# A change to a kernel

A Trainium2 kernel in Tile for eight cores. Each change is traced through the code before it is run; then its result is given, and at the end why.

## The inputs

From the reference program:

~~~python
D_MODEL = 1024
BATCH = 1
SEQ = 256
DEPTH = 2
CTX_LEN = 256
GRID_W = 64
HEAD_DIM = 64
N_MOD = 9
D_FF = 2816
EPS = 1e-6
NEG_INF = -1e30
NA_HEADS = 4
NA_WIN_H_MAX = 8
NA_WIN_W = 16
NA_QCB = 16
NA_KCB = 32
NA_WIDTH = NA_HEADS * HEAD_DIM
POOL_WINDOWS = (2, 4, 8, 16)
POOL_GROUPS = 4
POOL_WIDTH = 256
POOL_GC = POOL_WIDTH // POOL_GROUPS
GQA_Q_HEADS = 8
GQA_KV_HEADS = 2
GQA_GROUP = GQA_Q_HEADS // GQA_KV_HEADS
GQA_QB = 128
GQA_Q_WIDTH = GQA_Q_HEADS * HEAD_DIM
GQA_KV_WIDTH = GQA_KV_HEADS * HEAD_DIM
ROPE_THETA = 10000.0
OFF_A_Q = 0
OFF_A_K = OFF_A_Q + NA_WIDTH
OFF_A_V = OFF_A_K + NA_WIDTH
OFF_B_U = OFF_A_V + NA_WIDTH
OFF_C_Q = OFF_B_U + POOL_WIDTH
OFF_C_K = OFF_C_Q + GQA_Q_WIDTH
OFF_C_V = OFF_C_K + GQA_KV_WIDTH
D_IN = OFF_C_V + GQA_KV_WIDTH
D_MIX = NA_WIDTH + POOL_WIDTH + GQA_Q_WIDTH
kernel_name = 'hybrid_na_pool_gqa_macaron_dit'
_drawn_inputs = setup_float32
def setup_float32(seed: int = 0) -> dict:
    key = jax.random.key(0)
    ks = jax.random.split(key, 20)
    nrm = jax.random.normal
    f32 = jnp.float32
    return {
        'x': nrm(ks[0], (BATCH, SEQ, D_MODEL), f32),
        'c': nrm(ks[1], (BATCH, D_MODEL), f32),
        'ctx': nrm(ks[2], (BATCH, CTX_LEN, D_MODEL), f32),
        'c_ctx': nrm(ks[3], (D_MODEL,), f32),
        'w_ada': nrm(ks[4], (DEPTH, D_MODEL, N_MOD * D_MODEL), f32) * D_MODEL ** -0.5,
        'b_ada': nrm(ks[5], (DEPTH, N_MOD * D_MODEL), f32) * 0.02,
        'norm_g': 1.0 + 0.05 * nrm(ks[6], (DEPTH, 3, D_MODEL), f32),
        'ffn1_up': nrm(ks[7], (DEPTH, D_MODEL, 2 * D_FF), f32) * D_MODEL ** -0.5,
        'ffn1_down': nrm(ks[8], (DEPTH, D_FF, D_MODEL), f32) * D_FF ** -0.5,
        'ffn2_up': nrm(ks[9], (DEPTH, D_MODEL, 2 * D_FF), f32) * D_MODEL ** -0.5,
        'ffn2_down': nrm(ks[10], (DEPTH, D_FF, D_MODEL), f32) * D_FF ** -0.5,
        'w_in': nrm(ks[11], (DEPTH, D_MODEL, D_IN), f32) * D_MODEL ** -0.5,
        'w_out': nrm(ks[12], (DEPTH, D_MIX, D_MODEL), f32) * D_MIX ** -0.5,
        'na_rpb': nrm(ks[13], (DEPTH, NA_HEADS, 2 * NA_WIN_H_MAX - 1, 2 * NA_WIN_W - 1), f32) * 0.1,
        'pool_w': nrm(ks[14], (DEPTH, POOL_GROUPS, POOL_GC, POOL_GC), f32) * POOL_GC ** -0.5,
        'pool_scale': 1.0 + 0.1 * nrm(ks[15], (DEPTH, POOL_WIDTH), f32),
        'q_norm_g': 1.0 + 0.05 * nrm(ks[16], (DEPTH, HEAD_DIM), f32),
        'k_norm_g': 1.0 + 0.05 * nrm(ks[17], (DEPTH, HEAD_DIM), f32),
        'final_g': 1.0 + 0.05 * nrm(ks[18], (D_MODEL,), f32),
    }
def setup_float32(seed=0):
    import zlib
    import numpy as np
    out = dict(_drawn_inputs(seed))
    spreads = {}
    factors = {'na_rpb': 8.0, 'q_norm_g': 8.0, 'k_norm_g': 8.0}
    for name, (base, spread) in spreads.items():
        noise = np.random.default_rng([zlib.crc32(name.encode()), seed]).standard_normal(out[name].shape)
        drawn = base * np.exp(spread * noise) if base else spread * noise
        out[name] = __import__('jax').numpy.asarray(drawn.astype(out[name].dtype))
    for name, factor in factors.items():
        out[name] = (out[name] * factor).astype(out[name].dtype)
    return out
def setup_inputs():
    return {k: jnp.asarray(v).astype(jnp.bfloat16) for k, v in setup_float32(0).items()}
~~~

## The kernel

This version passes the check below. Parts that the changes do not touch are left out, as marked.

~~~python
import numpy as np
import concourse.bass as bass
from concourse import mybir
BF = mybir.dt.bfloat16
F32 = mybir.dt.float32
FH = mybir.dt.float16
ALU = mybir.AluOpType
ACTF = mybir.ActivationFunctionType
AXX = mybir.AxisListType.X
AX8 = ("core_a", "core_b", "hbm")
AX4 = ("core_a", "core_b")
GROUPS = [list(range(8))]
EPS = 1e-6
def input_shard_spec():
    return {
        "c": (None, AX8),
        "c_ctx": (AX8,),
        "w_ada": (None, AX8, None),
        "ffn1_down": (None, AX8, None),
        "ffn2_down": (None, AX8, None),
        "w_in": (None, AX8, None),
        "w_out": (None, None, AX8),
# ... lines 23 to 27 left out
def _bf16(a):
    import ml_dtypes
    return np.ascontiguousarray(a, dtype=np.float32).astype(ml_dtypes.bfloat16)
def _tables():
# ... lines 32 to 46 left out
    m = np.tile(m[None, :, None, :], (2, 1, 4, 1)).reshape(128, 256)
# ... lines 48 to 57 left out
    for r in range(8):
# ... lines 59 to 62 left out
        M = np.zeros((n, n), np.float32)
# ... lines 64 to 70 left out
def kernel(tc, ins, outs):
    nc = tc.nc
    out = outs[0]
    T = _tables()
# ... lines 75 to 78 left out
    wk = es.enter_context(tc.sbuf_pool(name="wk", bufs=2))
    pp = es.enter_context(tc.psum_pool(name="pp", bufs=2))
    def ps(tag="ms", dt=F32):
        return pp.tile([128, 512] if dt == F32 else [128, 1024], dt, name=tag, tag=tag, bufs={"up": 4, "dn": 2, "ms": 2}[tag])
    V, S, G, PE, SY = nc.vector, nc.scalar, nc.gpsimd, nc.tensor, nc.sync
# ... lines 84 to 97 left out
    for l in range(2):
        for i in range(3):
            for s in (0, 1):
# ... lines 101 to 106 left out
                hg[l, i, s] = cp.tile([128, 8, 258], FH, name=f"hg{l}{i}{s}")
                st[l, i, s] = cp.tile([128, 256], BF, name=f"st{l}{i}{s}")
        for i in (0, 2):
            for s in (0, 1):
# ... lines 111 to 115 left out
                ar[l, i, s] = cp.tile([128, 8, 256], FH, name=f"ar{l}{i}{s}")
        for s in (0, 1):
# ... lines 118 to 122 left out
            oa[l, s] = cp.tile([128, 8, 256], FH, name=f"oa{l}{s}")
    mr = [cp.tile([128, 8, n], F32, name=f"mr{j}") for j, n in enumerate((32, 6, 8, 18))]
    sh = [cp.tile([128, 8, 2], FH, name=f"sh{l}") for l in range(2)]
    wi = [cp.tile([128, 8, 448], BF, name=f"wi{l}") for l in range(2)]
    fo = ar[0, 0, 1]
    fs = cp.tile([128, 2, 8], F32, name="fs")
# ... lines 129 to 133 left out
    def bcast(dst, src, **kw):
        s_ = next(semi)
        inc = cc.remote_dma_broadcast_einops(dst, src, remote_sem=s_, **kw)
        cc.wait_inc(s_, inc, acquire=[dst])
# ... lines 138 to 140 left out
    WINDOW = 7000
    DEP = mybir.DependencyInfo(mybir.DependencyClass.Sync, mybir.DependencyReason.DATA)
    def mm(*a, **kw):
        st_["pe"] = PE.matmul(*a, **kw)
    def wl1(out_, in_, mark):
# ... lines 146 to 150 left out
        if mark is not None:
            tc.add_manual_dep(i_.ins, mark.ins.name, DEP, reason="pace")
            if n < 600:
                return
            if len(paced) >= 4:
                tc.add_manual_dep(i_.ins, paced[-4][0].ins.name, DEP, reason="pace")
# ... lines 157 to 159 left out
        for prev, m in reversed(paced):
            a += m
            if a > WINDOW:
                tc.add_manual_dep(i_.ins, prev.ins.name, DEP, reason="pace")
                break
        paced.append((i_, n))
    def warm(n):
        p_ = ps()
        for _ in range(n):
            mm(p_[:, 0:400], lhsT=cb[:, 0:128], rhs=cb[:, 0:400], start=True, stop=True)
    def wl(out_, in_):
        if st_["now"]:
            wl1(out_, in_, None)
        else:
            lq.append((out_, in_))
    def tick(n=1):
        ptick(2)
        if st_["now"]:
            return
        while n > 0 and lq:
            o_, i_ = lq.pop(0)
            if callable(o_):
                o_()
                continue
            wl1(o_, i_, st_["pe"])
            n -= 1 if o_.shape[0] * o_.shape[-1] > 128 * 256 else 0.34
    pq = []
    def ptick(n=1):
        while n > 0 and pq:
            pq.pop(0)()
            n -= 1
    def later(f):
        lq.append((f, None))
    def flush():
        while lq:
            tick(1)
    mhalf = cp.tile([128, 1], F32, name="mhalf")
    V.memset(mhalf[:], -0.5)
    tl = wk.tile([128, 1], F32, name="tl", bufs=1)
    S.activation(out=tl[:], in_=mhalf[:], func=ACTF.Tanh)
    cb = cp.tile([128, 656], BF, name="cb")
    SY.dma_start(out=cb[:, 0:400], in_=cb_d[:, 0:400])
    xf = {}
    def load_xf(s, f):
        xf[s] = wk.tile([128, 2, 1024], BF, name=f"xf{s}", tag="arsend", bufs=2)
        for a in range(2):
            f(out=xf[s][:, a, :], in_=ins["ctx" if s else "x"][0, a * 128:a * 128 + 128, :])
    load_xf(1, SY.dma_start)
    crow = cp.tile([128, 2], BF, name="crow")
    SY.dma_start(out=crow[:, 0:1], in_=ins["c"][0].unsqueeze(1))
    SY.dma_start(out=crow[:, 1:2], in_=ins["c_ctx"][:].unsqueeze(1))
    wada = [wp.tile([128, 9216], BF, name=f"wada{l}", tag="wada", bufs=1) for l in range(2)]
    SY.dma_start(out=wada[0][:, 0:2048], in_=ins["w_ada"][0, :, 0:2048])
    eye, anti, ones, sel, msk = cb[:, 0:128], cb[:, 128:256], cb[:, 256:384], cb[:, 384:400], cb[:, 400:656]
    ch = cp.tile([128, 256], FH, name="ch")
    eyeh, onesh = ch[:, 0:128], ch[:, 128:256]
    brow = cp.tile([128, 2, 128], BF, name="brow")
    V.memset(brow[:], 0.0)
    grow = cp.tile([128, 128], BF, name="grow")
    V.memset(grow[:], 0.0)
    grow2 = cp.tile([128, 128], BF, name="grow2")
# ... lines 221 to 225 left out
    def load_xin(s):
        xin[s] = wk.tile([128, 2, 128], BF, name=f"xin{s}", tag="qkn", bufs=2)
        wl(xin[s][:], ins["ctx" if s else "x"][0][:, bass.ds(pid * 128, 128)].rearrange("(a p) f -> p a f", p=128))
    V.tensor_copy(eyeh, eye)
    V.tensor_copy(onesh, ones)
    up, dn, wo, wraw = {}, {}, {}, {}
    def load_up(l, i):
        t = wp.tile([128, 8, 704], BF, name=f"up{l}{i}", tag="up", bufs=2)
        src = ins["ffn1_up" if i == 0 else "ffn2_up"]
        for b, k in [(b, k) for b in (0, 1) for k in (0, 2, 4, 6)] if (l, i) == (0, 0) else [(b, k) for k in (0, 2, 4, 6) for b in (0, 1)]:
            if (l, i, b, k) == (0, 0, 1, 0):
                load_xf(0, lambda out, in_: wl(out, in_))
            wl(t[:, k:k + 2, b * 352:b * 352 + 352],
               src[l, k * 128:k * 128 + 256, bass.ds(pid * 352 + b * 2816, 352)].rearrange("(k p) f -> p k f", p=128))
        up[l, i] = t
    def load_dn(l, i):
        t = wp.tile([128, 3, 1024], BF, name=f"dn{l}{i}", tag="dn", bufs=2)
        src = ins["ffn1_down" if i == 0 else "ffn2_down"]
        for j in range(2):
            wl(t[:, j, :], src[l, j * 128:j * 128 + 128, :])
        wl(t[0:96, 2, :], src[l, 256:352, :])
        dn[l, i] = t
    def load_win(l):
        wraw[l] = wk.tile([128, 1792], BF, name="wraw", tag="wraw", bufs=1)
        wl(wraw[l][:, 0:1024], ins["w_in"][l, :, 0:1024])
        wl(wraw[l][:, 1024:1792], ins["w_in"][l, :, 1024:1792])
    def load_ada(l, a, b, n):
        w = (b - a) // n
        for q in range(n):
            wl(wada[l][:, a + q * w:a + q * w + w], ins["w_ada"][l, :, a + q * w:a + q * w + w])
    def stage_win(l):
        w = wraw[l]
        sg = wk.tile([128, 8, 448], BF, name="wsg", tag="wsg", bufs=1)
# ... lines 259 to 270 left out
    def send_win(l, sg):
        ptick(99)
        bcast(wi[l][:], sg[:], rearrange="R p S f -> S p R f")
    def load_wo(l):
        t = wp.tile([128, 8, 2, 128], BF, name=f"wo{l}", tag="wo", bufs=2)
        src = ins["w_out"]
        for x_ in range(2):
            wl(t[0:64, :, x_, :], src[l, 512:1024, :].rearrange("(r p) d -> p r d", p=64))
        t2 = t[64:128].rearrange("p (g h) x d -> p g h x d", h=2)
        oas = src[l, 0:256, :].rearrange("(g p) d -> p g d", p=64)
        obs = src[l, 256:512, :].rearrange("(g p) d -> p g d", p=64)
        for h_ in range(2):
            wl(t2[:, :, h_, h_, :], oas)
            wl(t2[:, :, h_, 1 - h_, :], obs)
        wo[l] = t
    C, X = 1, 0
    th = wk.tile([128, 2], F32, name="cth")
    S.activation(out=th[:], in_=crow[:], func=ACTF.Tanh, scale=0.5)
    sc2 = cp.tile([128, 2], F32, name="sc2")
    V.scalar_tensor_tensor(out=sc2[:], in0=th[:], scalar=1.0, in1=crow[:], op0=ALU.add, op1=ALU.mult)
    scb = cp.tile([128, 2], FH, name="scb")
    V.tensor_scalar(out=scb[:], in0=sc2[:], scalar1=0.5, scalar2=None, op0=ALU.mult)
    mod = [cp.tile([128, 9, 2], F32, name=f"mod{l}") for l in range(2)]
    gs = [cp.tile([128, 3, 2], F32, name=f"gs{l}") for l in range(2)]
    ggs = {}
    gT = cp.tile([128, 16], F32, name="gT")
    bT = [cp.tile([128, 72], F32, name=f"bT{l}") for l in range(2)]
    h = [cp.tile([128, 256], F32, name=f"h{s}") for s in range(2)]
    ssend = {}
    HALF = ((1, 1, 0), (1, 2, 0))
    for l in range(2):
        for i in range(3):
            for s in range(2):
                if (l, i, s) in hg and (l, i) != (0, 0):
                    ssend[l, i, s] = cp.tile([128, 258], FH, name=f"ss{l}{i}{s}")
                    z_ = 129 if (l, i, s) in HALF else 257
                    V.memset(ssend[l, i, s][:, z_:z_ + 1], 0.0)
    e2 = cp.tile([2, 2, 128], BF, name="e2")
    V.tensor_copy(e2[:], cb[0:2, 0:2].unsqueeze(2).to_broadcast([2, 2, 128]))
    def prep_b(l):
        p_ = ps(dt=BF)
        PE.transpose(p_[:, 0:128], brow[:, l, :], eye)
        V.tensor_copy(bT[l][:], p_[:, 0:72])
    gF = cp.tile([128, 8], F32, name="gF")
    def prep_g():
        p_ = ps(dt=BF)
        PE.transpose(p_[:, 0:128], grow[:], eye)
        V.tensor_copy(gT[:, 0:6], p_[:, 0:6])
        V.tensor_copy(gF[:], p_[:, 8:16])
    ms0, xT = {}, {}
    def x_sq(s):
        m_ = wk.tile([128, 2], F32, name="xms", bufs=2)
        for a in range(2):
            S.activation(out=wada[0][:, s * 1024:s * 1024 + 1024], in_=xf[s][:, a, :], func=ACTF.Square, accum_out=m_[:, a:a + 1])
        ms0[s] = m_
    def x_rstd(s):
        ms = wk.tile([128, 2], F32, name="ms", bufs=2)
        V.tensor_scalar(out=ms[:], in0=ms0[s][:], scalar1=1.0 / 1024, scalar2=EPS, op0=ALU.mult, op1=ALU.add)
        rc = wk.tile([128, 2], F32, name="rc", bufs=2)
        G.tensor_tensor(out=rc[:], in0=ms[:], in1=mhalf[:].to_broadcast([128, 2]), op=ALU.pow)
        rcs[0, 0, s] = (rc, None)
    def x_T(s):
        xT[s] = [ps("dn", BF), ps("dn", BF)]
        for k in range(8):
            for a in range(2):
                PE.transpose(xT[s][k // 4][:, (k % 4) * 256 + a * 128:(k % 4) * 256 + a * 128 + 128], xf[s][:, a, k * 128:k * 128 + 128], eye)
    mF = cp.tile([128, 8, 2, 2], F32, name="mF")
    gsF = cp.tile([128, 8, 2], F32, name="gsF")
    def x_mods():
        V.tensor_reduce(out=mF[:].rearrange("p j m s -> p (j m s)"), in_=mr[0][:].rearrange("p r f -> p f r"), axis=AXX, op=ALU.add)
        V.scalar_tensor_tensor(out=gsF[:], in0=mF[:, :, 1, :], scalar=1.0, in1=gF[:].unsqueeze(2).to_broadcast([128, 8, 2]), op0=ALU.add, op1=ALU.mult)
    def x_G(s, vs):
        for k in range(8):
            o_, i_ = hg[0, 0, s][:, k, 0:256], xT[s][k // 4][:, (k % 4) * 256:(k % 4) * 256 + 256]
            if k in vs:
                V.tensor_scalar(out=o_, in0=i_, scalar1=gsF[:, k, s:s + 1], scalar2=None, op0=ALU.mult)
            else:
                S.activation(out=o_, in_=i_, func=ACTF.Copy, scale=gsF[:, k, s:s + 1])
        G.tensor_copy(hg[0, 0, s][:, :, 256:257], mF[:, :, 0, s:s + 1])
    def prep_vecs2():
        p_ = ps(dt=BF)
        PE.transpose(p_[:, 0:128], grow2[:], eye)
        V.tensor_copy(gT[:, 6:10], p_[:, 6:10])
    def prep_x(s):
        p_ = ps(dt=BF)
        for a in range(2):
            PE.transpose(p_[:, a * 128:a * 128 + 128], xin[s][:, a, :], eye)
        S.copy(h[s][:], p_[:, 0:256])
    def mods(l, m0, m1, dst):
        n = m1 - m0
        p_ = ps("up")
# ... lines 362 to 366 left out
        snd = wk.tile([128, 8, n * 2], F32, name=f"msnd_{n}", bufs=1)
# ... lines 368 to 375 left out
    def mods_in(l, m0, m1, dst):
        V.tensor_reduce(out=mod[l][:, m0:m1, :].rearrange("p m s -> p (m s)"), in_=dst[:].rearrange("p r f -> p f r"), axis=AXX, op=ALU.add)
    def mod_vecs(l, i0, i1):
        n = i1 - i0
        V.scalar_tensor_tensor(out=gs[l][:, i0:i1, :], in0=mod[l][:].rearrange("p (i m) s -> p i m s", m=3)[:, i0:i1, 1, :], scalar=1.0,
                               in1=gT[:, l * 3 + i0:l * 3 + i1].unsqueeze(2).to_broadcast([128, n, 2]), op0=ALU.add, op1=ALU.mult)
        for i in range(i0, i1):
            for s in range(2):
                if (l, i, s) in ssend:
                    z_ = 128 if (l, i, s) in HALF else 256
                    G.tensor_copy(ssend[l, i, s][:, z_:z_ + 1], mod[l][:, 3 * i, s:s + 1])
    def gate(l, m):
        G.tensor_scalar(out=mod[l][:, m, :], in0=mod[l][:, m, :], scalar1=0.25, scalar2=None, op0=ALU.mult)
    nxt = lambda l, i: (l, i + 1) if i < 2 else (l + 1, 0)
    def pre_h(l, i, s):
        l2, i2 = nxt(l, i)
        gg = cp.tile([128, 1], F32, name=f"gg{l}{i}{s}")
        g2 = gs[l2][:, i2, s:s + 1] if l2 < 2 else gT[:, 6:7]
        G.tensor_tensor(out=gg[:], in0=mod[l][:, 3 * i + 2, s:s + 1], in1=g2, op=ALU.mult)
        hG = wk.tile([128, 256], F32, name=f"hG{s}", bufs=1)
        V.tensor_scalar(out=hG[:], in0=h[s][:], scalar1=g2, scalar2=None, op0=ALU.mult)
        ggs[l, i, s] = (gg, hG)
    sqs = {}
    def stats_sq(l, i, s):
        sqs[l, i, s] = wk.tile([128, 256], BF, name="sq")
        S.activation(out=sqs[l, i, s][:], in_=h[s][:], func=ACTF.Square)
    def STAT(l, i, s):
        sq = sqs[l, i, s]
        p_ = ps()
        mm(p_[0:16, 0:256], lhsT=sel, rhs=sq[:], start=True, stop=True)
        ss_ = wk.tile([16, 256], BF, name="stsend", bufs=3)
        S.copy(ss_[:], p_[0:16, 0:256])
        bcast(st[l, i, s][:], ss_[:], repeat="R p f -> S (R p) f")
    def upd_h(l, i, s, p_):
        l2, i2 = nxt(l, i)
        gg, hG = ggs[l, i, s]
        if l2 < 2:
            sd = ssend[l2, i2, s]
            V.scalar_tensor_tensor(out=sd[:, 0:256], in0=p_[:, 0:256], scalar=gg[:], in1=hG[:], op0=ALU.mult, op1=ALU.add)
            bcast(hg[l2, i2, s][:], sd[:], repeat="R p f -> S p R f")
        V.scalar_tensor_tensor(out=h[s][:], in0=p_[:, 0:256], scalar=mod[l][:, 3 * i + 2, s:s + 1], in1=h[s][:], op0=ALU.mult, op1=ALU.add)
        if l2 < 2:
            stats_sq(l2, i2, s)
    def first_h(s):
        sd = ssend[0, 0, s]
        V.tensor_scalar(out=sd[:, 0:256], in0=h[s][:], scalar1=gs[0][:, 0, s:s + 1], scalar2=None, op0=ALU.mult)
        bcast(hg[0, 0, s][:], sd[:], repeat="R p f -> S p R f")
    rcs, Rs = {}, {}
    def rstd_col(l, i, s):
        pc = ps()
        for t in range(2):
            mm(pc[:, t:t + 1], lhsT=st[l, i, s][:, t * 128:t * 128 + 128], rhs=ones[:, 0:1], start=True, stop=True)
        ms = wk.tile([128, 2], F32, name="ms", bufs=2)
        V.tensor_scalar(out=ms[:], in0=pc[:, 0:2], scalar1=1.0 / 1024, scalar2=EPS, op0=ALU.mult, op1=ALU.add)
        rc = wk.tile([128, 2], F32, name="rc", bufs=2)
        G.tensor_tensor(out=rc[:], in0=ms[:], in1=mhalf[:].to_broadcast([128, 2]), op=ALU.pow)
        rcs[l, i, s] = (rc, None)
    def rstd_dg(l, i, s):
        rc = rcs[l, i, s][0]
        dg = wk.tile([128, 2, 128], FH, name="dg", bufs=2)
        for t in range(2):
            V.tensor_scalar(out=dg[:, t, :], in0=eyeh, scalar1=rc[:, t:t + 1], scalar2=None, op0=ALU.mult)
        rcs[l, i, s] = (rc, dg)
    def rstd_row(l, i, s):
        rc, dg = rcs[l, i, s]
        p_ = ps()
        mm(p_[:, 0:256], lhsT=onesh, rhs=dg[:].rearrange("p t c -> p (t c)"), start=True, stop=True)
        R = wk.tile([128, 256], F32, name="Rt", bufs=2)
        S.copy(R[:], p_[:, 0:256])
        Rs[l, i, s] = R
    hids, upst, dnst = {}, {}, {}
    def U(l, i, s, t, part):
        w = 128 if t < 2 else 96
        x_ = hg[l, i, s]
        W = up[l, i]
        if t == 0 and part == 0:
            hids[l, i, s] = wk.tile([128, 3, 256], FH, name="hid", bufs=2)
        p_ = ps("up")
        off = 352 * part + t * 128
        for k in range(8):
            mm(p_[0:w, 0:257], lhsT=W[:, k, off:off + w], rhs=x_[:, k, 0:257], start=(k == 0), stop=(k == 7))
        upst[l, i, s, t, part] = p_
        tick()
    zcs = {}
    def Ea(l, i, s, t):
        w = 128 if t < 2 else 96
        pa = upst[l, i, s, t, 0]
        za = wk.tile([128, 256], FH, name="za")
        zc = wk.tile([128, 256], FH, name="zc")
        th = wk.tile([128, 256], FH, name="th")
        ba = wk.tile([128, 1], F32, name="ba", bufs=3)
        V.tensor_copy(ba[0:w], pa[0:w, 256:257])
        V.tensor_tensor(out=za[0:w], in0=pa[0:w, 0:256], in1=Rs[l, i, s][0:w], op=ALU.mult)
        S.activation(out=zc[0:w], in_=za[0:w], func=ACTF.Identity, bias=ba[0:w])
        S.activation(out=th[0:w], in_=zc[0:w], func=ACTF.Tanh, scale=0.5)
        zcs[l, i, s, t] = (zc, th)
    def Eb(l, i, s, t):
        w = 128 if t < 2 else 96
        pb = upst[l, i, s, t, 1]
        zb = wk.tile([128, 256], FH, name="zb")
        V.tensor_tensor(out=zb[0:w], in0=pb[0:w, 0:256], in1=Rs[l, i, s][0:w], op=ALU.mult)
        zcs[l, i, s, t] += (zb,)
    def Ew(l, i, s, t):
        w = 128 if t < 2 else 96
        pb = upst[l, i, s, t, 1]
        zc, th, zb = zcs[l, i, s, t]
        ww = wk.tile([128, 256], FH, name="ww")
        V.scalar_tensor_tensor(out=ww[0:w], in0=zb[0:w], scalar=pb[0:w, 256:257], in1=zc[0:w], op0=ALU.add, op1=ALU.mult)
        zcs[l, i, s, t] = (th, ww)
    def Eh(l, i, s, t):
        w = 128 if t < 2 else 96
        th, ww = zcs[l, i, s, t]
        V.scalar_tensor_tensor(out=hids[l, i, s][0:w, t, :], in0=th[0:w], scalar=1.0, in1=ww[0:w], op0=ALU.add, op1=ALU.mult)
    def U0(l, i, s):
        U(l, i, s, 0, 0)
        if (l, i, s) not in rcs:
            rstd_col(l, i, s)
        U(l, i, s, 0, 1)
    def U1(l, i, s):
        U(l, i, s, 1, 0)
        rstd_dg(l, i, s)
        rstd_row(l, i, s)
        Ea(l, i, s, 0)
        Eb(l, i, s, 0)
        Ea(l, i, s, 1)
        U(l, i, s, 1, 1)
    def U2(l, i, s):
        Ew(l, i, s, 0)
        Eb(l, i, s, 1)
        Eh(l, i, s, 0)
        U(l, i, s, 2, 0)
        Ea(l, i, s, 2)
        Ew(l, i, s, 1)
        Eh(l, i, s, 1)
        U(l, i, s, 2, 1)
    def U3(l, i, s):
        Eb(l, i, s, 2)
        Ew(l, i, s, 2)
        Eh(l, i, s, 2)
    def dmm(l, i, s, p_, j, t):
        w = 128 if t < 2 else 96
        o_ = (j % 2) * 256
        mm(p_[:, o_:o_ + 256], lhsT=dn[l, i][0:w, t, j * 128:j * 128 + 128], rhs=hids[l, i, s][0:w, t, :],
                  start=(t == 0 and j % 2 == 0), stop=(t == 2), skip_group_check=True)
    def D1(l, i, s):
        pl = [ps("up"), ps("up"), ps("dn"), ps("dn")]
        dnst[l, i, s] = pl
        for t in range(2):
            for j in range(8):
                dmm(l, i, s, pl[j // 2], j, t)
            tick()
    def D2(l, i, s):
        pl = dnst[l, i, s]
        sd = wk.tile([128, 8, 256], FH, name="arsend", tag="arsend", bufs=2)
        for j in range(8):
            dmm(l, i, s, pl[j // 2], j, 2)
            if j % 2:
                b = j // 2
                (S.copy if b != 1 else V.tensor_copy)(sd[:, 2 * b:2 * b + 2, :].rearrange("p j f -> p (j f)"), pl[b][:])
        bcast(ar[l, i, s][:], sd[:], rearrange="R p S f -> S p R f")
        tick()
    def SUM(l, i, s):
        p_ = ps()
        for r in range(8):
            mm(p_[:, 0:256], lhsT=eyeh, rhs=ar[l, i, s][:, r, :], start=(r == 0), stop=(r == 7))
        tick()
        upd_h(l, i, s, p_)
    gq = cp.tile([128, 2, 2, 64], BF, name="gq")
    tabc = [cp.tile([128, 2, 2, 64], F32, name=f"tabc{l}") for l in range(2)]
    tabs = [cp.tile([128, 2, 2, 64], F32, name=f"tabs{l}") for l in range(2)]
    gcx = [cp.tile([128, 2, 64], F32, name=f"gcx{l}") for l in range(2)]
    biasm = [cp.tile([128, 256], BF, name=f"biasm{l}") for l in range(2)]
    poolw = cp.tile([64, 2, 64], BF, name="poolw")
    pmt = cp.tile([128, 2, 128], FH, name="pmt")
    rope = wk.tile([128, 2, 2, 64], F32, name="rope", bufs=1)
    def mixer_loads():
        wl(cb[:, 400:656], cb_d[:, 400:656])
        wl(grow2[6:7, :], ins["final_g"][:].unsqueeze(0))
        wl(grow2[8:10, 0:64], ins["pool_scale"][:, :])
        wl(rope[:], rope_d[:, :, :, :])
        for j, nm in ((0, "q_norm_g"), (1, "k_norm_g")):
            wl(gq[:, :, j, :], ins[nm][:, :].unsqueeze(0).to_broadcast([128, 2, 64]))
        wl(poolw[:], ins["pool_w"][:, 0, :, :].rearrange("l c d -> c l d"))
        wl(pmt[:], pm_d[bass.ds(pid, 1), :, :, :].rearrange("a p s t -> p (a s) t"))
        for l in range(2):
            base = ins["na_rpb"][l, 0, :, :]
            for q in range(2):
                off = l * 465 + (7 - q) * 31 + 15 - 63 - (pid % 2) * 62
                wl(biasm[l][q * 64:q * 64 + 64, :].rearrange("p (r c) -> p r c", c=64),
                   bass.AP(base.tensor, off, [[1, 64], [31, 4], [1, 64]]))
    def consts_v(l):
        for j in range(2):
            V.tensor_scalar(out=gcx[l][:, j, :], in0=gq[:, l, j, :], scalar1=0.125 if j == 0 else 1.0, scalar2=None, op0=ALU.mult)
    def consts_g(l):
        def tt(o_, a, b, op):
            pq.append(lambda: G.tensor_tensor(out=o_, in0=a, in1=b, op=op))
        f = lambda ap, y: ap.rearrange("p (x y c) -> p x y c", y=2, c=16)[:, :, y, :]
        for t in range(2):
            tt(tabc[l][:, t], rope[:, 0, t, :].unsqueeze(1).to_broadcast([128, 2, 64]), gcx[l][:], ALU.mult)
            for j in range(2):
                for x_ in range(2):
                    tt(f(tabs[l][:, t, j, :], x_), f(rope[:, 1, t, :], x_), f(gcx[l][:, j, :], 1 - x_), ALU.mult)
        tt(biasm[l][:], biasm[l][:], msk, ALU.add)
    biasB = {}
    def win_bias(l):
        p_ = ps()
        for k in range(8):
            mm(p_[0:2, 0:320], lhsT=sh[l][:, k, :], rhs=wi[l][:, k, 0:320], start=(k == 0), stop=(k == 7))
        for s in (C, X):
            t = wk.tile([128, 320], F32, name=f"biasB{s}", bufs=1)
            biasB[l, s] = t
        hl = wk.tile([2, 2, 320], BF, name="biasHL", tag="arsend", bufs=2)
        V.tensor_copy(hl[:, 0, :], p_[0:2, 0:320])
        V.tensor_tensor(out=hl[:, 1, :], in0=p_[0:2, 0:320], in1=hl[:, 0, :], op=ALU.subtract)
        return hl
    def win_bias2(l, hl):
        for s in (C, X):
            p_ = ps()
            mm(p_[:, 0:320], lhsT=e2[:, s, :], rhs=hl[:, 0, :], start=True, stop=False)
            mm(p_[:, 0:320], lhsT=e2[:, s, :], rhs=hl[:, 1, :], start=False, stop=True)
            S.copy(biasB[l, s][:], p_[:, 0:320])
    need_q = lambda l, s: not (l == 1 and s == 1)
    kcT, kaT, qcT, qaT, vv, qkn, oss = {}, {}, {}, {}, {}, {}, {}
    ppl = {}
    xts = {}
    def P0t(l, s, t, col=True):
        if s == 1 and t == 0:
            kcT[l] = wk.tile([64, 512], FH, name="kcT", bufs=1)
            kaT[l] = wk.tile([64, 512], FH, name="kaT", bufs=1)
        c0, c1 = (0, 320) if need_q(l, s) else (64, 256)
        if t == 0 and col:
            rstd_col(l, 1, s)
        p_ = ps("up")
        for k in range(8):
            mm(p_[:, c0:c1], lhsT=(HH[1, t][:, k, 0:128] if (l, 1, s) in HALF else hg[l, 1, s][:, k, t * 128:t * 128 + 128]), rhs=wi[l][:, k, c0:c1], start=(k == 0), stop=(k == 7))
        tick()
        ppl[l, s, t] = p_
    def XT(l, s, t):
        j0 = 0 if need_q(l, s) else 1
        if t == 0:
            xts[l, s] = (wk.tile([128, 2, 2, 64], F32, name="xt", bufs=2), wk.tile([128, 2, 2], F32, name="rq"))
        xt, rq = xts[l, s]
        rc = rcs[l, 1, s][0]
        V.scalar_tensor_tensor(out=xt[:, t, j0:2].rearrange("p a c -> p (a c)"), in0=ppl[l, s, t][:, j0 * 64:128], scalar=rc[:, t:t + 1], in1=biasB[l, s][:, j0 * 64:128], op0=ALU.mult, op1=ALU.add)
        sq = wk.tile([128, 2, 64], BF, name="sqk", bufs=2)
        for j in range(j0, 2):
            S.activation(out=sq[:, j, :], in_=xt[:, t, j, :], func=ACTF.Square, scale=0.125, accum_out=rq[:, t, j:j + 1])
    def RQ(l, s, t):
        xt, rq = xts[l, s]
        j0 = 0 if need_q(l, s) else 1
        G.tensor_scalar(out=rq[:, t, j0:2], in0=rq[:, t, j0:2], scalar1=EPS, scalar2=None, op0=ALU.add)
        G.tensor_tensor(out=rq[:, t, j0:2], in0=rq[:, t, j0:2], in1=mhalf[:].to_broadcast([128, 2 - j0]), op=ALU.pow)
    qkA = {}
    def AR(l, s):
        xt, rq = xts[l, s]
        j0 = 0 if need_q(l, s) else 1
        x4 = xt[:].rearrange("p t j c -> p (t j) c")
        A = wk.tile([128, 4, 64], F32, name="ropeA", bufs=1)
        A4 = A[:].rearrange("p (t j) c -> p t j c", j=2)
        if s == 0:
            V.tensor_tensor(out=A[:], in0=x4, in1=tabc[l][:].rearrange("p t j c -> p (t j) c"), op=ALU.mult)
            B = wk.tile([128, 4, 64], F32, name="ropeB", bufs=1)
            f = lambda ap, yy: ap.rearrange("p a (x y c) -> p (a x) y c", y=2, c=16)[:, :, yy, :]
            for y in range(2):
                V.tensor_tensor(out=f(B[:], y), in0=f(x4, 1 - y), in1=f(tabs[l][:].rearrange("p t j c -> p (t j) c"), y), op=ALU.mult)
            V.tensor_tensor(out=A[:], in0=A[:], in1=B[:], op=ALU.add)
        else:
            V.tensor_tensor(out=A4[:, :, j0:2, :], in0=xt[:, :, j0:2, :], in1=gcx[l][:, j0:2, :].unsqueeze(1).to_broadcast([128, 2, 2 - j0, 64]), op=ALU.mult)
        qkA[l, s] = (A, rq)
    def P0w(l, s):
        A, rq = qkA[l, s]
        j0 = 0 if need_q(l, s) else 1
        qk = wk.tile([128, 4, 64], FH, name="qkn", tag="qkn", bufs=2)
        q4 = lambda t: t[:].rearrange("p (t j) c -> p t j c", j=2)[:, :, j0:2, :]
        V.tensor_tensor(out=q4(qk), in0=q4(A), in1=rq[:, :, j0:2].unsqueeze(3).to_broadcast([128, 2, 2 - j0, 64]), op=ALU.mult)
        qkn[l, s] = qk
    def VV(l, s):
        rc = rcs[l, 1, s][0]
        vv[l, s] = wk.tile([128, 2, 192], FH, name=f"vu{s}")
        c1 = 320 if need_q(l, s) else 256
        for t in range(2):
            V.scalar_tensor_tensor(out=vv[l, s][:, t, 0:c1 - 128], in0=ppl[l, s, t][:, 128:c1], scalar=rc[:, t:t + 1], in1=biasB[l, s][:, 128:c1], op0=ALU.mult, op1=ALU.add)
    def PK(l, s):
        p_ = ps("up")
        if (l, 1, s) in HALF:
            for a, n in ((0, 129), (1, 128)):
                for k in range(8):
                    mm(p_[:, a * 130:a * 130 + n], lhsT=wi[l][:, k, 320:448], rhs=HH[1, a][:, k, 0:n], start=(k == 0), stop=(k == 7))
        else:
            for k in range(8):
                mm(p_[:, 0:257], lhsT=wi[l][:, k, 320:448], rhs=hg[l, 1, s][:, k, 0:257], start=(k == 0), stop=(k == 7))
        ppl[l, s, 2] = p_
        tick()
    def PKv(l, s):
        p_ = ppl[l, s, 2]
        z = wk.tile([128, 256], F32, name="zqk", tag="zqk", bufs=1)
        bq = wk.tile([128, 1], F32, name="bq")
        if (l, 1, s) in HALF:
            V.tensor_tensor(out=z[:].rearrange("p (a c) -> p a c", a=2), in0=p_[:, 0:260].rearrange("p (a c) -> p a c", a=2)[:, :, 0:128],
                            in1=Rs[l, 1, s][:].rearrange("p (a c) -> p a c", a=2), op=ALU.mult)
            V.tensor_copy(bq[:], p_[:, 128:129])
        else:
            V.tensor_tensor(out=z[:], in0=p_[:, 0:256], in1=Rs[l, 1, s][:], op=ALU.mult)
            V.tensor_copy(bq[:], p_[:, 256:257])
        S.activation(out=kaT[l][:, s * 256:s * 256 + 256], in_=z[64:128, :], func=ACTF.Identity, bias=bq[64:128])
        if need_q(l, s):
            qaT[l, s] = wk.tile([64, 128], FH, name=f"qaT{s}")
            V.tensor_scalar(out=qaT[l, s][:], in0=z[0:64, bass.ds(myh, 128)], scalar1=bq[0:64], scalar2=0.125, op0=ALU.add, op1=ALU.mult)
    def TR(l, s):
        qk = qkn[l, s]
        p_ = ps("ms", FH)
        for j in (1, 0):
            for t in range(2):
                if j == 0 and not need_q(l, s):
                    continue
                PE.transpose(p_[0:64, (j * 2 + t) * 128:(j * 2 + t) * 128 + 128], qk[:, 2 * t + j, :], eyeh)
        S.copy(kcT[l][:, s * 256:s * 256 + 256], p_[0:64, 256:512])
        if need_q(l, s):
            qcT[l, s] = wk.tile([64, 256], FH, name=f"qcT{s}")
            V.tensor_copy(qcT[l, s][:], p_[0:64, 0:256])
    Pst = {}
    def SC(l, s, u):
        k0 = 0 if s == 0 else 256
        nk = 512 - k0
        if (l, s) not in oss:
            oss[l, s] = wk.tile([128, 256], FH, name="osend", bufs=2)
        sp = ps("dn" if (s == 1 and u == 2) else "up")
        if u < 2:
            mm(sp[:, 0:nk], lhsT=qcT[l, s][:, u * 128:u * 128 + 128], rhs=kcT[l][:, k0:512], start=True, stop=True)
        else:
            mm(sp[:, 0:nk], lhsT=qaT[l, s][:], rhs=kaT[l][:, k0:512], start=True, stop=(s == 1))
            if s == 0:
                mm(sp[:, 0:256], lhsT=anti, rhs=biasm[l][:], start=False, stop=True)
        nm = wk.tile([128, 1], F32, name="nm", bufs=3)
        tick()
        Pst[l, s, u] = (sp, nm, nk)
    def SX(l, s, u):
        sp, nm, nk = Pst[l, s, u]
        V.tensor_reduce(out=nm[:], in_=sp[:, 0:nk], axis=AXX, op=ALU.max, negate=True)
        P = wk.tile([128, 512], FH, name="P", bufs=3)
        sm = wk.tile([128, 1], F32, name="sm", bufs=3)
        S.activation(out=P[:, 0:nk], in_=sp[:, 0:nk], func=ACTF.Exp, bias=nm[:], accum_out=sm[:])
        Pst[l, s, u] = (P, sm, nk)
    def SN(l, s, u):
        P, sm, nk = Pst[l, s, u]
        V.reciprocal(out=sm[:], in_=sm[:])
        V.tensor_scalar(out=P[:, 0:nk], in0=P[:, 0:nk], scalar1=sm[:], scalar2=None, op0=ALU.mult)
        Pst[l, s, u] = P
    def TP(l, s, u):
        nt = 4 if s == 0 else 2
        P = Pst[l, s, u]
        tp = ps("dn", FH)
        for t in range(nt):
            PE.transpose(tp[:, t * 128:t * 128 + 128], P[:, t * 128:t * 128 + 128], eyeh)
        PT = wk.tile([128, 4, 128], FH, name="PT", bufs=2)
        S.copy(PT[:, 0:nt, :].rearrange("p a b -> p (a b)"), tp[:, 0:nt * 128])
        Pst[l, s, u] = PT
    def PV(l, s, u):
        nt = 4 if s == 0 else 2
        PT = Pst[l, s, u]
        os_ = oss[l, s]
        op = ps()
        for t in range(nt):
            kt = t + (0 if s == 0 else 2)
            vu = vv[l, 0 if kt < 2 else 1]
            vo = 0 if u < 2 else 64
            mm(op[0:64, 0:128], lhsT=vu[:, kt % 2, vo:vo + 64], rhs=PT[:, t, :], start=(t == 0), stop=(t == nt - 1))
        if u < 2:
            S.copy(os_[0:64, u * 128:u * 128 + 128], op[0:64, 0:128])
        else:
            V.tensor_copy(os_[64:128, bass.ds(myh, 128)], op[0:64, 0:128])
    def POOL(l, s):
        yp = ps()
        for t in range(2):
            mm(yp[0:64, 0:128], lhsT=vv[l, s][:, t, 128:192], rhs=pmt[:, t, :], start=(t == 0), stop=(t == 1))
        y = wk.tile([64, 128], FH, name="ypool")
        S.copy(y[:], yp[0:64, 0:128])
        Pst[l, s, 3] = y
    def POOL2(l, s):
        if (l, s) not in oss:
            oss[l, s] = wk.tile([128, 256], FH, name="osend", bufs=2)
        zp = ps()
        mm(zp[0:64, 0:128], lhsT=poolw[:, l, :], rhs=Pst[l, s, 3][:], start=True, stop=True)
        V.tensor_scalar(out=oss[l, s][64:128, bass.ds(oth, 128)], in0=zp[0:64, 0:128], scalar1=gT[0:64, 8 + l:9 + l], scalar2=None, op0=ALU.mult)
    def OSEND(l, s):
        bcast(oa[l, s][:], oss[l, s][:], repeat="R p f -> S p R f")
    def WO(l, s):
        p_ = ps()
        for hh in range(2):
            for r in range(8):
                mm(p_[:, hh * 128:hh * 128 + 128], lhsT=wo[l][:, r, hh, :], rhs=oa[l, s][:, r, hh * 128:hh * 128 + 128], start=(r == 0), stop=(r == 7))
        tick()
        upd_h(l, 1, s, p_)
    def shift_bcast(l):
        t = wk.tile([128, 2], FH, name="shs")
        V.tensor_copy(t[:], mod[l][:, 3, :])
        bcast(sh[l][:], t[:], repeat="R p f -> S p R f")
    flat = lambda t: t[:].rearrange("p r f -> p (r f)")
    HH = {}
    for l, i, s in HALF:
        HH[i, 0] = flat(hg[l, i, s])[:, 0:1040].rearrange("p (r f) -> p r f", f=130)
        HH[i, 1] = flat(hg[l, i, s])[:, 1040:2064].rearrange("p (r f) -> p r f", f=128)
    cut = lambda t, a: flat(t)[:, a * 1024:a * 1024 + 1024].rearrange("p (r f) -> p r f", f=128)
    half = lambda ap, a: ap[:, a * 128:a * 128 + 128]
    OA = [cut(oa[1, X], a) for a in range(2)]
    AA = {(i, a): cut(ar[1, i, X], a) for a in range(2) for i in (0, 2)}
    FO = [cut(fo, a) for a in range(2)]
    def hOSEND(a):
        bcast(OA[a], half(oss[1, X], a), repeat="R p f -> S p R f")
    def hWO(a):
        p_ = ps()
        for r in range(8):
            mm(p_[:, 0:128], lhsT=wo[1][:, r, a, :], rhs=OA[a][:, r, :], start=(r == 0), stop=(r == 7))
        return p_
    def hUPD(i, a, p_):
        gg, hG = ggs[1, i, X]
        sd = ssend[1, i + 1, X]
        V.scalar_tensor_tensor(out=sd[:, a * 130:a * 130 + 128], in0=p_[:, 0:128], scalar=gg[:], in1=half(hG, a), op0=ALU.mult, op1=ALU.add)
        bcast(HH[i + 1, a], sd[:, 0:130] if a == 0 else sd[:, 130:258], repeat="R p f -> S p R f")
        V.scalar_tensor_tensor(out=half(h[X], a), in0=p_[:, 0:128], scalar=mod[1][:, 3 * i + 2, X:X + 1], in1=half(h[X], a), op0=ALU.mult, op1=ALU.add)
    def hSTAT(i, a):
        sq = wk.tile([128, 256], BF, name="sq")
        S.activation(out=sq[:, 0:128], in_=half(h[X], a), func=ACTF.Square)
        p_ = ps()
        mm(p_[0:16, 0:128], lhsT=sel, rhs=sq[:, 0:128], start=True, stop=True)
        ss_ = wk.tile([16, 256], BF, name="stsend", bufs=3)
        S.copy(ss_[:, 0:128], p_[0:16, 0:128])
        bcast(half(st[1, i, X], a), ss_[:, 0:128], repeat="R p f -> S (R p) f")
    R2 = {}
    def hCOL(i, a):
        if a == 0:
            rcs[1, i, X] = (wk.tile([128, 2], F32, name="rc", bufs=2), wk.tile([128, 2, 128], FH, name="dg", bufs=2))
        rc, dg = rcs[1, i, X]
        pc = ps()
        mm(pc[:, 0:1], lhsT=half(st[1, i, X], a), rhs=ones[:, 0:1], start=True, stop=True)
        ms = wk.tile([128, 2], F32, name="ms", bufs=2)
        V.tensor_scalar(out=ms[:, 0:1], in0=pc[:, 0:1], scalar1=1.0 / 1024, scalar2=EPS, op0=ALU.mult, op1=ALU.add)
        G.tensor_tensor(out=rc[:, a:a + 1], in0=ms[:, 0:1], in1=mhalf[:], op=ALU.pow)
    def hDG(i, a):
        rc, dg = rcs[1, i, X]
        V.tensor_scalar(out=dg[:, a, :], in0=eyeh, scalar1=rc[:, a:a + 1], scalar2=None, op0=ALU.mult)
    def hROW(i, a):
        p_ = ps()
        mm(p_[:, 0:128], lhsT=onesh, rhs=rcs[1, i, X][1][:, a, :], start=True, stop=True)
        R = wk.tile([128, 256], F32, name="Rt", bufs=2)
        S.copy(R[:, 0:128], p_[:, 0:128])
        R2[a] = R
    ub = {}
    b6 = cp.tile([128, 2, 3], F32, name="b6")
    hh_ = {}
    def hU(a, t, part):
        w = 128 if t < 2 else 96
        if t == 0:
            ub[a, part] = ps("up")
        n = 129 if a == 0 else 128
        o_ = t * 130
        off = 352 * part + t * 128
        for k in range(8):
            mm(ub[a, part][0:w, o_:o_ + n], lhsT=up[1, 2][:, k, off:off + w], rhs=HH[2, a][:, k, 0:n], start=(k == 0), stop=(k == 7))
    def ubv(a, part, t0, t1, w, c0=0, c1=128):
        return ub[a, part][0:w, 0:390].rearrange("p (t c) -> p t c", c=130)[:, t0:t1, c0:c1]
    eo = {}
    def hEm(a, part, t0, t1):
# ... lines 839 to 842 left out
        z = wk.tile([128, 2, 128], FH, name="zb" if part else "za")
        V.tensor_tensor(out=z[0:w, 0:n, :], in0=ubv(a, part, t0, t1, w), in1=R2[a][0:w, 0:128].unsqueeze(1).to_broadcast([w, n, 128]), op=ALU.mult)
        eo[a, part, t0] = z
        if part == 0:
            zc = wk.tile([128, 2, 128], FH, name="zc")
            th = wk.tile([128, 2, 128], FH, name="th")
# ... lines 849 to 852 left out
    def hEh(a, t0, t1):
        w = 128 if t1 < 3 else 96
        n = t1 - t0
        if t0 == 0:
            hh_[a] = wk.tile([128, 3, 256], FH, name="hid", bufs=2)
        zb = eo[a, 1, t0]
        zc, th = eo[a, 2, t0]
        ww = wk.tile([128, 2, 128], FH, name="ww")
        for t in range(n):
            V.scalar_tensor_tensor(out=ww[0:w, t, :], in0=zb[0:w, t, :], scalar=b6[0:w, 1, t0 + t:t0 + t + 1], in1=zc[0:w, t, :], op0=ALU.add, op1=ALU.mult)
        V.scalar_tensor_tensor(out=hh_[a][0:w, t0:t1, 0:128], in0=th[0:w, 0:n, :], scalar=1.0, in1=ww[0:w, 0:n, :], op0=ALU.add, op1=ALU.mult)
    def hdm(i, a, hid, ts):
        pl, sdf = eo["pl", i, a]
        for t in ts:
            w = 128 if t < 2 else 96
            for j in range(8):
                o_ = (j % 4) * 128
                mm(pl[j // 4][:, o_:o_ + 128], lhsT=dn[1, i][0:w, t, j * 128:j * 128 + 128], rhs=hid[0:w, t],
                   start=(t == 0 and j % 4 == 0), stop=(t == 2), skip_group_check=True)
                if t == 2 and j % 4 == 3:
# ... lines 873 to 877 left out
    def hD0(i, a):
        pl = [ps("dn"), ps("dn")] if a == 0 else [ps("up"), ps("up")]
        sd = wk.tile([128, 8, 256], FH, name="arsend", tag="arsend", bufs=2)
        eo["pl", i, a] = (pl, flat(sd))
    def hD(a):
        hD0(2, a)
        hdm(2, a, hh_[a][:, :, 0:128], (0, 1, 2))
    def hSUM(i, a):
        p_ = ps()
        for r in range(8):
            mm(p_[:, 0:128], lhsT=eyeh, rhs=AA[i, a][:, r, :], start=(r == 0), stop=(r == 7))
        return p_
    def hF1(a):
        p_ = hSUM(2, a)
        gg, hG = ggs[1, 2, X]
        V.scalar_tensor_tensor(out=half(h[X], a), in0=p_[:, 0:128], scalar=mod[1][:, 8, X:X + 1], in1=half(h[X], a), op0=ALU.mult, op1=ALU.add)
        sq = wk.tile([128, 256], BF, name="sq")
        S.activation(out=sq[:, 0:128], in_=half(h[X], a), func=ACTF.Square)
        hf = wk.tile([128, 256], FH, name="hf", bufs=1) if a == 0 else eo["hf"]
# ... lines 897 to 899 left out
        mm(p2[:, 0:1], lhsT=sq[:, 0:128], rhs=ones[:, 0:1], start=True, stop=True)
        p_ = ps("dn", FH)
        PE.transpose(p_[:, 0:128], half(hf, a), eyeh)
        fss = wk.tile([128, 2], F32, name="fss", bufs=1) if a == 0 else eo["fss"]
# ... lines 904 to 906 left out
        fsd = wk.tile([128, 256], FH, name="fsd", bufs=1) if a == 0 else eo["fsd"]
        eo["fsd"] = fsd
        V.tensor_copy(half(fsd, a), p_[:, 0:128])
        bcast(FO[a], half(fsd, a), repeat="R p f -> S p R f")
    def hF2(a):
        rf = wk.tile([128, 1], F32, name="rf", bufs=2)
        V.tensor_reduce(out=rf[:], in_=fs[:, a, :], axis=AXX, op=ALU.add)
        G.tensor_tensor(out=rf[:], in0=rf[:], in1=mhalf[:], op=ALU.pow)
        o = wk.tile([128, 8, 128], BF, name="oout", tag="arsend", bufs=2)
        V.tensor_scalar(out=o[:], in0=FO[a], scalar1=rf[:], scalar2=None, op0=ALU.mult)
        (SY if a == 0 else S).dma_start(out=out[0, a * 128:a * 128 + 128, :].rearrange("p (r d) -> p r d", d=128), in_=o[:])
    load_up(0, 0)
    load_dn(0, 0)
    load_win(0)
    load_ada(0, 2048, 5120, 3)
    load_ada(0, 5120, 9216, 4)
    st_["now"] = False
    x_T(C)
    prep_b(0)
    mods(0, 0, 2, mr[0])
    prep_g()
    warm(7)
    x_mods()
    x_G(C, (0, 2, 4, 5, 7))
    x_sq(C)
    x_rstd(C)
    U(0, 0, C, 0, 0)
    prep_b(1)
    rstd_dg(0, 0, C)
    U(0, 0, C, 1, 0)
    rstd_row(0, 0, C)
    Ea(0, 0, C, 0)
    U(0, 0, C, 2, 0)
    Ea(0, 0, C, 1)
    U(0, 0, C, 0, 1)
    sg = stage_win(0)
    send_win(0, sg)
    x_T(X)
    Eb(0, 0, C, 0)
    Ew(0, 0, C, 0)
    Ea(0, 0, C, 2)
    Eh(0, 0, C, 0)
    U(0, 0, C, 1, 1)
    Eb(0, 0, C, 1)
    Ew(0, 0, C, 1)
    Eh(0, 0, C, 1)
    x_G(X, (0, 1, 2, 3))
    U(0, 0, C, 2, 1)
    x_sq(X)
    load_xin(C)
    load_xin(X)
    mixer_loads()
    load_wo(0)
    load_up(0, 2)
    load_dn(0, 2)
    load_win(1)
    load_ada(1, 0, 9216, 9)
    later(lambda: load_up(1, 0))
    later(lambda: load_dn(1, 0))
    later(lambda: load_wo(1))
    later(lambda: load_up(1, 2))
    later(lambda: load_dn(1, 2))
    mods(0, 2, 5, mr[1])
    U3(0, 0, C)
    D1(0, 0, C)
    x_rstd(X)
    U0(0, 0, X)
    D2(0, 0, C)
    prep_x(C)
    prep_x(X)
    U1(0, 0, X)
    consts_v(0)
    mods_in(0, 2, 5, mr[1])
    gate(0, 2)
    mod_vecs(0, 1, 2)
    shift_bcast(0)
    pre_h(0, 0, C)
    U2(0, 0, X)
    consts_g(0)
    SUM(0, 0, C)
    U3(0, 0, X)
    pre_h(0, 0, X)
    D1(0, 0, X)
    STAT(0, 1, C)
    prep_vecs2()
    hl = win_bias(0)
    D2(0, 0, X)
    mods(0, 5, 9, mr[2])
    P0t(0, C, 0)
    win_bias2(0, hl)
    XT(0, C, 0)
    RQ(0, C, 0)
    P0t(0, C, 1)
    XT(0, C, 1)
    RQ(0, C, 1)
    rstd_dg(0, 1, C)
    AR(0, C)
    SUM(0, 0, X)
    PK(0, C)
    P0w(0, C)
    VV(0, C)
    rstd_row(0, 1, C)
    TR(0, C)
    PKv(0, C)
    POOL(0, C)
    STAT(0, 1, X)
    SC(0, C, 0); SC(0, C, 1); SC(0, C, 2)
    SX(0, C, 0); SX(0, C, 1); SN(0, C, 0)
    SX(0, C, 2); SN(0, C, 1); SN(0, C, 2)
    POOL2(0, C)
    P0t(0, X, 0, col=False)
    TP(0, C, 0)
    TP(0, C, 1)
    mods_in(0, 5, 9, mr[2])
    gate(0, 8)
    mod_vecs(0, 2, 3)
    pre_h(0, 1, C)
    PV(0, C, 0); TP(0, C, 2); PV(0, C, 1); PV(0, C, 2)
    OSEND(0, C)
    rstd_col(0, 1, X)
    P0t(0, X, 1)
    XT(0, X, 0)
    RQ(0, X, 0)
    XT(0, X, 1)
    RQ(0, X, 1)
    rstd_dg(0, 1, X)
    AR(0, X)
    PK(0, X)
    WO(0, C)
    P0w(0, X)
    VV(0, X)
    rstd_row(0, 1, X)
    TR(0, X)
    PKv(0, X)
    POOL(0, X)
    SC(0, X, 0); SC(0, X, 1); SC(0, X, 2)
    STAT(0, 2, C)
    SX(0, X, 0); SX(0, X, 1); SN(0, X, 0)
    POOL2(0, X)
    sg = stage_win(1)
    U(0, 2, C, 0, 0)
    TP(0, X, 0)
    SX(0, X, 2); SN(0, X, 1); SN(0, X, 2)
    TP(0, X, 1)
    rstd_col(0, 2, C)
    U(0, 2, C, 0, 1)
    pre_h(0, 1, X)
    PV(0, X, 0); TP(0, X, 2); PV(0, X, 1)
    PV(0, X, 2)
    OSEND(0, X)
    U1(0, 2, C)
    WO(0, X)
    U2(0, 2, C)
    STAT(0, 2, X)
    send_win(1, sg)
    U3(0, 2, C)
    mods(1, 0, 9, mr[3])
    D1(0, 2, C)
    U0(0, 2, X)
    D2(0, 2, C)
    U1(0, 2, X)
    mods_in(1, 0, 9, mr[3])
    gate(1, 2); gate(1, 8)
    mod_vecs(1, 0, 3)
    pre_h(0, 2, C)
    U2(0, 2, X)
    SUM(0, 2, C)
    U3(0, 2, X)
    pre_h(0, 2, X)
    shift_bcast(1)
    consts_v(1)
    D1(0, 2, X)
    STAT(1, 0, C)
    D2(0, 2, X)
    consts_g(1)
    pre_h(1, 0, C)
    U0(1, 0, C); U1(1, 0, C)
    SUM(0, 2, X)
    pre_h(1, 0, X)
    U2(1, 0, C)
    STAT(1, 0, X)
    U3(1, 0, C)
    D1(1, 0, C)
    U0(1, 0, X)
    D2(1, 0, C)
    U1(1, 0, X); U2(1, 0, X)
    SUM(1, 0, C)
    U3(1, 0, X)
    for a in range(2):
        hD0(0, a)
        hdm(0, a, hids[1, 0, X][:, :, a * 128:a * 128 + 128], (0, 1))
    STAT(1, 1, C)
    for a in range(2):
        hdm(0, a, hids[1, 0, X][:, :, a * 128:a * 128 + 128], (2,))
    hl = win_bias(1)
    P0t(1, C, 0)
    for a in range(2):
        hUPD(0, a, hSUM(0, a))
    win_bias2(1, hl)
    XT(1, C, 0)
    RQ(1, C, 0)
    P0t(1, C, 1)
    hSTAT(1, 0)
    hSTAT(1, 1)
    XT(1, C, 1)
    RQ(1, C, 1)
    VV(1, C)
    rstd_dg(1, 1, C)
    AR(1, C)
    PK(1, C)
    P0t(1, X, 0, col=False)
    hCOL(1, 0)
    P0w(1, C)
    P0t(1, X, 1)
    hCOL(1, 1)
    XT(1, X, 0)
    RQ(1, X, 0)
    XT(1, X, 1)
    RQ(1, X, 1)
    rstd_row(1, 1, C)
    TR(1, C)
    PKv(1, C)
    hDG(1, 0)
    hDG(1, 1)
    AR(1, X)
    pre_h(1, 1, X)
    ptick(99)
    PK(1, X)
    P0w(1, X)
    VV(1, X)
    rstd_row(1, 1, X)
    TR(1, X)
    PKv(1, X)
    POOL(1, X)
    SC(1, X, 0); SC(1, X, 1); SC(1, X, 2)
    SX(1, X, 0); SX(1, X, 1); SN(1, X, 0)
    POOL2(1, X)
    TP(1, X, 0)
    SX(1, X, 2); SN(1, X, 1); SN(1, X, 2)
    TP(1, X, 1)
    PV(1, X, 0); TP(1, X, 2); PV(1, X, 1); PV(1, X, 2)
    hOSEND(0)
    hOSEND(1)
    warm(5)
    flush()
    pa = hWO(0)
    pb = hWO(1)
    hUPD(1, 0, pa)
    hUPD(1, 1, pb)
    hSTAT(2, 0)
    hSTAT(2, 1)
    pre_h(1, 2, X)
    hU(0, 0, 0)
    hU(0, 1, 0)
    hCOL(2, 0)
    hDG(2, 0)
    hU(0, 2, 0)
    hCOL(2, 1)
    hU(0, 0, 1)
    hU(0, 1, 1)
    hROW(2, 0)
    hDG(2, 1)
    hU(0, 2, 1)
    hEm(0, 0, 0, 2)
    hEm(0, 1, 0, 2)
    hEm(0, 0, 2, 3)
    hROW(2, 1)
    hU(1, 0, 0)
    hU(1, 1, 0)
    hU(1, 2, 0)
    hEh(0, 0, 2)
    hEm(0, 1, 2, 3)
    hEh(0, 2, 3)
    hEm(1, 0, 0, 2)
    hU(1, 0, 1)
    hU(1, 1, 1)
    hU(1, 2, 1)
    hEm(1, 1, 0, 2)
    hEm(1, 0, 2, 3)
    hEh(1, 0, 2)
    hEm(1, 1, 2, 3)
    hEh(1, 2, 3)
    hD(0)
    hD(1)
    warm(2)
    hF1(0)
    hF1(1)
    hF2(0)
    hF2(1)
    es.close()
~~~

## The check

Each version is built for the chip and then run in the instruction-level simulator with its race detector on. The run must end, and the outputs must be finite and agree with the reference within bounds. A version can fail by a data race, a semaphore race, a deadlock, NaN or inf, wrong values, a read of memory that it has not written, or a refusal by the build. The simulator fills memory that was never written with NaN and refuses most reads of bytes that still belong to an earlier tile. Tile gives a tile its slot at its first write; tiles of one tag take their slots in the order in which the code first writes them, while other ready work may be reordered; a deadlock over slots is found when the kernel is built. The race detector takes semaphore waits and drains, with what follows from them, as order. Queue order serves between TensorE's matmuls and transposes, except in the row-tile case below; on another engine it does not order a compute instruction's write after an earlier compute instruction's read, whatever the distance. It also counts as data races, when nothing orders them, two engines on one PSUM bank and 32-partition quadrant, reads included; two matmuls from different row tiles of one tiling mode into one bank and quadrant; and two Pool instructions in which different Q7 cores both read or both write the same 16 partitions, the cores being counted from each operand's start partition. A wait on an engine's compute instruction covers its earlier compute instructions. Most reads of SBUF or PSUM bytes last written under another tensor's name are refused, padding included.

## Change 1, to the kernel above

~~~diff
--- before.py
+++ after.py
@@ -578,13 +578,13 @@
         tt(biasm[l][:], biasm[l][:], msk, ALU.add)
     biasB = {}
     def win_bias(l):
-        p_ = ps()
+        p_ = ps("dn" if l else "ms")
         for k in range(8):
             mm(p_[0:2, 0:320], lhsT=sh[l][:, k, :], rhs=wi[l][:, k, 0:320], start=(k == 0), stop=(k == 7))
         for s in (C, X):
             t = wk.tile([128, 320], F32, name=f"biasB{s}", bufs=1)
             biasB[l, s] = t
-        hl = wk.tile([2, 2, 320], BF, name="biasHL", tag="arsend", bufs=2)
+        hl = wk.tile([2, 2, 320], BF, name="biasHL", tag="wsg", bufs=1)
         V.tensor_copy(hl[:, 0, :], p_[0:2, 0:320])
         V.tensor_tensor(out=hl[:, 1, :], in0=p_[0:2, 0:320], in1=hl[:, 0, :], op=ALU.subtract)
         return hl
@@ -1107,8 +1107,8 @@
     RQ(1, C, 0)
     P0t(1, C, 1)
     hSTAT(1, 0)
+    XT(1, C, 1)
     hSTAT(1, 1)
-    XT(1, C, 1)
     RQ(1, C, 1)
     VV(1, C)
     rstd_dg(1, 1, C)
@@ -1117,13 +1117,13 @@
     P0t(1, X, 0, col=False)
     hCOL(1, 0)
     P0w(1, C)
+    rstd_row(1, 1, C)
     P0t(1, X, 1)
     hCOL(1, 1)
     XT(1, X, 0)
     RQ(1, X, 0)
     XT(1, X, 1)
     RQ(1, X, 1)
-    rstd_row(1, 1, C)
     TR(1, C)
     PKv(1, C)
     hDG(1, 0)
~~~

### Trace

1. The hunks.
 - `win_bias` PSUM: for l=1 `p_` moves from tag `ms` (2 banks) to tag `dn` (2 banks); for l=0 `ps("ms")` equals `ps()`.
 - `win_bias` SBUF: `hl` [2,2,320] BF moves from tag `arsend` (2 slots) to tag `wsg` (1 slot), shared with `sg` of `stage_win`.
 - Layer 1: `XT(1, C, 1)` moves ahead of `hSTAT(1, 1)`.
 - Layer 1: `rstd_row(1, 1, C)` moves from after `XT(1, X, 1)` to between `P0w(1, C)` and `P0t(1, X, 1)`; it touches one `ms` bank and one `Rt` slot.

2. The `dn` bank for l=1. The previous `dn` tiles are `pl = [ps("dn"), ps("dn")] if a == 0` in `hD0(0, 0)`. Could the single new tile wait for a bank never freed? Both are filled by `hdm(0, a, ..., (0, 1))` and finished by `(2,)`, all before `hl = win_bias(1)`. Their readers sit in the partly left out tail of `hdm`, under `t == 2 and j % 4 == 3`, so they too are emitted before `win_bias(1)`. The new tile's readers are the `V.tensor_copy` and the subtract right after it. The next `dn` request is `TP(1, X, 0)`, since `SC(1, X, 2)` has s=0 and takes `up`. At most two tiles are live at a time, and no earlier instruction needs a later one.

3. Contents of that bank. `mm(p_[0:2, 0:320], ..., start=(k == 0)` clears the accumulate bits over the bank's quadrant, per the Trainium skill's PSUM page, so the old `pl` sums do not leak in. Only `p_[0:2, 0:320]` is read, and exactly that is written. The bank passes from the evacuating copy to PE through the tile release, so no two engines share it at once. The subtract has one PSUM input and one SBUF input, which that page allows.

4. The `wsg` slot, in order of first writes:
 - sg0: `stage_win(0)`, sent by `send_win(0, sg)`.
 - hl0: `win_bias(0)`, last read in `win_bias2(0, hl)`.
 - sg1: `stage_win(1)`, sent by `send_win(1, sg)`.
 - hl1: `win_bias(1)`, last read in `win_bias2(1, hl)`.

 Is any lifetime interleaved? `stage_win` is partly left out, and `ptick(99)` in `send_win` hints at deferred copies. Whenever they are emitted, sg1's copies follow the call `stage_win(1)`, which is well after `win_bias2(0, hl)`; sg0's copies and send precede `win_bias(0)`, and sg1's precede `win_bias(1)`. The four lives are disjoint in code order.

5. Could the wait on the sg0 send close a cycle? hl0 is computed from a product with `wi[0]`, whose arrival already requires the win broadcasts. sg0's send waits on nothing from hl0. For sg1, the copies wait for the two `e2` matmul pairs reading hl0; those depend on sg0 through `wi[0]` and through hl0's wait for the slot. The chain is acyclic.

6. Stale bytes in the shared slot. sg1 now follows hl0 on partitions 0 and 1, bytes 0 to 1279. The send reads the whole of `sg`; the matmuls read `wi` columns 0:320 and 320:448 for every k, so the copies must cover every byte in each call, and the send of sg0, on a fresh slot, would otherwise be a read of memory not written. In the other direction `hl[:, 0, :]` and `hl[:, 1, :]` are both written for partitions 0:2 before `rhs=hl[:, 0, :]`. The slot stays at 7168 bytes, and `arsend` stays at 4096 per slot, so there is no growth.

7. `arsend` without hl. Remaining sequence near layer 0: xf1, xf0, sd(0,0,C), sd(0,0,X). xf0's readers `x_T(X)` and `x_sq(X)` precede `D1(0, 0, C)`. In layer 1, two half-sends are followed by the `hD0(2, a)` pair, then `oout`. Removing one tile only shifts the rotation; each holder is sent before the second tile after it.

8. `XT(1, C, 1)` earlier. It reads `ppl[1, C, 1]` from `P0t(1, C, 1)`, `rc` from `rstd_col` in `P0t(1, C, 0)` and `biasB` from `win_bias2(1, hl)`, all earlier. `hSTAT` shares only independent operands; its `sq` tag differs from `sqk`. The broadcast order is unchanged.

9. `rstd_row(1, 1, C)` earlier. `dg` comes from `rstd_dg(1, 1, C)`, still before it. X's `dg` is first written in `hDG(1, 0)`, later, in the other slot. `Rt` takes the slot of the (1,0,C) row, whose readers ended with `U3(1, 0, C)`; `PKv(1, C)` reads it later. In `ms` its order becomes hCOL(1,0), rstd_row, hCOL(1,1), each read at once. The `up` demand is the same: `P0t(1, X, 1)` reuses `ppl[1, C, 0]`, released by `VV(1, C)`.

10. Pacing marks. `wl1` is partly left out, but its mark is `st_["pe"]` at `tick()`, which in `P0t` follows that block's own matmuls, so the moved `rstd_row` matmul changes no mark.

11. No fault was found. The riskiest new access is hl0's write in the one `wsg` slot between two sends; `send_win(0, sg)` before it and `win_bias2(0, hl)` before `stage_win(1)` close it. The forecast is a pass.

Verdict before the run: it passes the check (chance of passing: 92 in 100).

### Result

The version passed the check.

## Why change 1 passed

A near version deadlocked:

~~~text
concourse.bass_interp.DeadlockException: Deadlock detected!
Tile dn_749 (needed by I-750, InstMatmult from kernel.py::144) is waiting for a slot of tag 'dn' (without tag= or offset=, a tile's tag is its name) of pool 'pp' (bufs=2); all of that tag's slots are held by dn_716, dn_717.
If the tiles on a line above must be live at the same time, raise bufs= for their tag or give some of them another tag.
Core 0, ins I-751, InstMatmult from kernel.py::144 deadlocked waiting for instruction I-750, InstMatmult from kernel.py::144 to start in instruction I-751
[cut]
~~~

From that version to this one:

~~~diff
--- before.py
+++ after.py
@@ -579,5 +579,5 @@
     biasB = {}
     def win_bias(l):
-        p_ = ps("dn")
+        p_ = ps("dn" if l else "ms")
         for k in range(8):
             mm(p_[0:2, 0:320], lhsT=sh[l][:, k, :], rhs=wi[l][:, k, 0:320], start=(k == 0), stop=(k == 7))
~~~

The place most likely to break was the tag of `p_` in `win_bias`, because the two layers call it at different points. In layer 0 the order is `D1(0, 0, X)`, `STAT(0, 1, C)`, `prep_vecs2()`, `hl = win_bias(0)`, `D2(0, 0, X)`. `D1` puts partial sums in `ps("dn"), ps("dn")`, both slots of that tag; the matmuls for t=2 and the copies that free the banks come only in `D2`. With `ps("dn")` for both layers, the first matmul of `win_bias(0)` asks for a third `dn` tile whose release lies behind it.

The message fits: `dn_749`, needed by I-750, waits while `dn_716` and `dn_717` hold all the slots. Those two are likely the pair of `D1(0, 0, X)`; the message does not name their code.

`ps("dn" if l else "ms")` keeps layer 0 on `ms`. For l=1, `hdm(0, a, hids[1, 0, X]..., (2,))` for both halves stands before `hl = win_bias(1)`, so the `dn` pair has its last matmuls first; the copies are in the left-out tail of `hdm`. The rule, from the code and the message: where `tc.manual_schedule` fixes PE's order, a PSUM tile's first matmul must follow in code order the last matmul of a holder of its slot.

On a chip. No chip run of this version is shown, and a pass in the simulator leaves that open.

The trace in hindsight. The forecast was right. Step 2 decided it: both `dn` tiles of `hD0(0, 0)` get their t=2 matmuls before `win_bias(1)`, and the next request is `TP(1, X, 0)`. Recounted: `up` holds C's two projections, PK and X's first before `P0t(1, X, 1)`; `hl` takes 1280 bytes per partition, `wsg` 7168. Step 2 leaned on the left-out tail of `hdm`, steps 4 and 6 on `stage_win`, step 10 on `wl1`. The pass settles that the copies free the `dn` pair in time, which is found when the kernel is built, and for the simulator that `sg` is fully written in the shared slot. The trace did not ask why layer 0 must stay off `dn`; the near version's run answers that.

To carry over. When a helper called at several places moves to another PSUM tag, check at each call which tiles of that tag are still open, with their last matmul or evacuation later in the code. A tag that is free at one call can be fully held at another.
